# A change to a kernel

A Trainium2 kernel in Tile. Each change is traced through the code before it is run; then its result is given, and at the end why.

## The inputs

From the reference program:

~~~python
D_MODEL = 1024
BATCH = 1
SEQ = 256
DEPTH = 2
CTX_LEN = 256
GRID_W = 64
NORM_EPS = 1e-6
GDN_HEADS = 8
GDN_HEAD_DIM = 128
GDN_WIDTH = GDN_HEADS * GDN_HEAD_DIM
GDN_CHUNK = 64
QKV_CONV = 5
CMLP_GROUPS = 4
CMLP_CHUNK = 128
CMLP_WIDTH = 512
CMLP_GROUP_DIM = CMLP_WIDTH // CMLP_GROUPS
POOL_WINDOWS = (2, 4, 8, 16)
POOL_GROUPS = 4
POOL_WIDTH = 512
POOL_GROUP_DIM = POOL_WIDTH // POOL_GROUPS
N_BRANCH = 3
IN_SIZES = (GDN_WIDTH, GDN_WIDTH, GDN_WIDTH, GDN_WIDTH, 2 * GDN_HEADS, 2 * GDN_HEADS,
            CMLP_WIDTH, CMLP_WIDTH, POOL_WIDTH, N_BRANCH * D_MODEL)
IN_COLS = sum(IN_SIZES)
N_EXPERTS = 16
EXPERT_FF = 1024
EC_CAPACITY = 2
kernel_name = 'hybrid_gdn_cmlp_pool_ecmoe_dit'
~~~

The reference program's inputs, by name, type and shape:

~~~text
x: float32 [1, 256, 1024]
c: float32 [1, 1024]
ctx: float32 [1, 256, 1024]
c_ctx: float32 [1024]
w_ada: float32 [2, 1024, 6144]
b_ada: float32 [2, 6144]
norm1_w: float32 [2, 1024]
norm2_w: float32 [2, 1024]
w_in: float32 [2, 1024, 8736]
qkv_conv_w: float32 [2, 5, 3072]
gdn_a_log: float32 [2, 2, 8]
gdn_dt_bias: float32 [2, 2, 8]
gdn_norm_w: float32 [2, 128]
cmlp_ln_w: float32 [2, 512]
cmlp_ln_b: float32 [2, 512]
cmlp_w_s: float32 [2, 4, 128, 128]
cmlp_b_s: float32 [2, 4, 128]
pool_w: float32 [2, 4, 128, 128]
pool_scale: float32 [2, 512]
w_br_a: float32 [2, 1024, 1024]
w_br_b: float32 [2, 512, 1024]
w_br_c: float32 [2, 512, 1024]
w_out: float32 [2, 1024, 1024]
w_router: float32 [2, 1024, 16]
w_gate: float32 [2, 16, 1024, 1024]
w_up: float32 [2, 16, 1024, 1024]
w_down: float32 [2, 16, 1024, 1024]
final_norm_w: float32 [1024]
~~~

## The kernel

This version passes the check below. Parts that the changes do not touch are left out, as marked.

~~~python
import numpy as np
import concourse.bass as bass
from concourse import mybir
F32 = mybir.dt.float32
F32R = mybir.dt.float32r
U32 = mybir.dt.uint32
I32 = mybir.dt.int32
AF = mybir.ActivationFunctionType
ALU = mybir.AluOpType
AX = mybir.AxisListType
PSUM = bass.MemoryType.PSUM
DRAM = bass.MemoryType.DRAM
D = 1024
EPS = 1e-6
NH = 8
WINDOWS = (2, 4, 8, 16)
NE = 16
CAP = 32
BIG = 1e30
COL_Q, COL_K, COL_V, COL_Z = 0, 1024, 2048, 3072
COL_AB = 4096
COL_U, COL_VG, COL_P = 4128, 4640, 5152
COL_G = 5664
LEVELS = (1, 2, 4, 8, 16)
C_ID, C_ONE, C_CUM, C_NB, C_NM, C_IC, C_PX, C_IOTA, C_PCOL = 0, 128, 256, 512, 768, 1088, 1120, 1632, 1888
C_LEN = 1890
# ... lines 27 to 51 left out
        same = (r // (2 * b)) == (q // (2 * b))
# ... lines 53 to 90 left out
PAGE = 2048
PAGES = 25
UNIT = 32
class Tl:
    def __init__(s, prog, shape, dt, space, name, lim):
        s.prog, s.shape, s.dt, s.space, s.name, s.lim = prog, list(shape), dt, space, name, lim
        n = 1
        for d in shape[1:]:
            n *= d
        s.n = n
        s.size = -(-n // UNIT) * UNIT
        s.addr, s.alive, s.left, s.first, s.last = None, False, 0, None, None
        s.writes, s.reads, s.pe = [], [], None
# ... lines 104 to 119 left out
class Page:
    def __init__(s, i, dt, cls=None):
        s.i, s.dt, s.cls, s.tile = i, dt, cls, None
    def real(s, prog):
        if s.tile is None:
            s.tile = prog.pool.tile([128, PAGE], s.dt, tag=f"page{s.i}", bufs=1, name=f"page{s.i}")
        return s.tile
class View:
    def __init__(s, tile, chain=()):
        s.tile, s.chain = tile, chain
    def __getitem__(s, i):
        return View(s.tile, s.chain + ((0, i),))
    def rearrange(s, pat, /, **kw):
        return View(s.tile, s.chain + ((1, pat, kw),))
    def bitcast(s, dt):
        return View(s.tile, s.chain + ((2, dt),))
    def to_broadcast(s, sh):
        return View(s.tile, s.chain + ((3, sh),))
    def rows(s, off, dims):
        return View(s.tile, s.chain + ((4, off, dims),))
    def ap(s, addr):
# ... lines 141 to 153 left out
    def real(s):
        return s.ap(s.tile.addr)
# ... lines 156 to 158 left out
    def __init__(s, prog, eng):
        s.prog, s.eng = prog, eng
    def __getattr__(s, fn):
        return lambda *a, **k: s.prog.record(s.eng, fn, a, k)
# ... lines 163 to 179 left out
class Prog:
    def __init__(s, nc, pool, banks, limits):
        s.nc, s.pool, s.banks = nc, pool, banks
        s.probe = Page(0, F32).real(s)
        s.ops, s.bias, s.gate, s.win, s.limits = [], 0, 0, limits["window"], limits
        s.tensor, s.vector, s.scalar, s.gpsimd = (Eng(s, (e,)) for e in ("pe", "dve", "act", "pool"))
        s.sync = Eng(s, ("dma",))
        s.ad = Eng(s, ("act", "dve"))
        s.any = Eng(s, ("act", "dve", "pool"))
        s.av, s.vg = Eng(s, ("act", "dve")), Eng(s, ("dve", "pool"))
    def tile(s, shape, dt=F32, name="", lim=None):
        return View(Tl(s, shape, dt, "sbuf", name, lim))
    def bank(s, name="", lim="ps"):
        return View(Tl(s, [128, 512], F32, "psum", name, lim))
    def dram(s, ap, name=""):
        t = Tl(s, list(ap.shape), F32, "dram", name, None)
        t.addr = ap
        return View(t)
# ... lines 198 to 201 left out
        op.succ, op.tiles, op.deps = [], {}, set()
# ... lines 203 to 252 left out
        def free(ap):
            n = 1
            for d in tuple(ap.shape)[1:]:
                n *= d
            return n
        def views():
            for v in list(op.a) + list(op.k.values()):
                if not isinstance(v, View) and hasattr(v, "shape") and hasattr(v, "ap"):
                    yield v
# ... lines 262 to 281 left out
        rate = 1.92 if wide == 2 and not psum and op.fn in ("copy", "tensor_copy", "tensor_scalar", "scale") else 0.96
# ... lines 283 to 285 left out
    def order(s):
# ... lines 287 to 289 left out
        N = len(ops)
# ... lines 291 to 298 left out
        use = lambda t: ([("ps", 1)] if t.space == "psum" else [("sb", t.size)]) + (
            [(t.lim, 1)] if t.lim in s.limits else [])
        tiles = []
# ... lines 302 to 376 left out
        def release(t):
            t.alive = False
            for r, z in use(t):
                prof[r][front[0]:t.last + 1] -= z
            give(t, t.addr)
# ... lines 382 to 392 left out
        same = {"pe": 0.0, "act": 155.0, "dve": 130.0, "pool": 105.0, "dma": 1000.0}
# ... lines 394 to 398 left out
        def backlog(o, x):
            return sum(ops[y[1]].cost[o] for y in ready[o] if y < x and len(ops[y[1]].eng) == 1 and not started[y[1]])
# ... lines 401 to 405 left out
        while left:
# ... lines 407 to 423 left out
            for e in engines:
# ... lines 425 to 440 left out
                while queues:
# ... lines 442 to 450 left out
                    if started[op.i]:
                        continue
                    if len(op.eng) > 1 and any(
                            o != e and max(freeat[o], now) + op.cost[o] + backlog(o, x) < now + op.cost[e] for o in op.eng):
                        aside.append(x)
                        tries += 1
                        continue
                    if op.i - front[0] > op.win or front[0] < op.gate or not alloc(op):
                        aside.append(x)
                        tries += 1
# ... lines 461 to 502 left out
    def emit(s, out):
        eng = {"pe": s.nc.tensor, "act": s.nc.scalar, "dve": s.nc.vector, "pool": s.nc.gpsimd, "dma": s.nc.sync}
        r = lambda v: v.real() if isinstance(v, View) else v
        for op in out:
            a, k, fn = [r(v) for v in op.a], {n: r(v) for n, v in op.k.items()}, op.fn
            if fn == "copy":
                fn = "tensor_copy"
                if op.on == "act":
# ... lines 511 to 522 left out
XAT = 4
CALLS = (-2, -1)
EAT = 8
EARLY = 3
LATE = 600
ORDER = ((), (), (0, 1), (2, 3))
FILL = (3, 1, 1)
ROOM = dict(w=0, wa=4096)
EVERY = (0.6, 1.4)
NY = 2
WIN = (2000, 1200, 5000)
class Mix:
    def __init__(s, l, k, full):
        s.l, s.k, s.full = l, k, full
        s.off, s.qoff = 256 * k, 256 * k if l == 0 else 0
        s.ya = [None] * 4
class Net:
    def __init__(s, tc, t, out, dbg=None):
        s.tc, s.t, s.out = tc, t, out
    def act(s, out, in_, func, **kw):
        s.nc.scalar.activation(out, in_, func, **kw)
    def tt(s, out, a, b, op, eng=None):
        (eng or s.nc.vector).tensor_tensor(out, a, b, op=op)
    def mm(s, out, lhsT, rhs, start, stop, chk=True):
        s.nc.tensor.matmul(out, lhsT, rhs, start=start, stop=stop, skip_group_check=not chk)
    def bc_rows(s, ap, off, dims):
        if isinstance(ap, View):
            return ap.rows(off, dims)
        return bass.AP(tensor=ap.tensor, offset=ap.offset + off, ap=[[0, 128]] + dims)
    def mod_rows(s, l, k, c):
        return s.modd[l][c // 2].rows((64 * (c % 2) + k) * 512, [[32 * 512, 2], [1, 512]])
    def bank(s, name):
        return s.p.bank(name)
    def rsqrt(s, out, x, shape):
        V = s.nc.vector
        y = s.p.tile([128] + shape, F32, name="rq")
        p = s.p.tile([128] + shape, F32, name="rq")
        V.tensor_scalar(out.bitcast(I32), x.bitcast(I32), -0.5, float(0x5f3759df), op0=ALU.mult, op1=ALU.add)
        for _ in range(2):
            s.tt(y, out, out, ALU.mult)
            s.tt(y, y, x, ALU.mult)
            V.tensor_scalar(p, y, 0.375, -1.25, op0=ALU.mult, op1=ALU.add)
            s.tt(p, p, y, ALU.mult)
            V.scalar_tensor_tensor(out, p, 1.875, out, op0=ALU.add, op1=ALU.mult)
    def rms_scale(s, out, ss):
        v = s.p.tile([128, 2], F32, name="rm")
        s.nc.vector.tensor_scalar(v, ss, 1.0 / D, EPS, op0=ALU.mult, op1=ALU.add)
        s.rsqrt(out, v, [2])
    def run(s):
        tc, t = s.tc, s.t
        limits = dict(w=4, hi=5, wa=5, we=16, fill=0.92, window=800, spare=0, clock=4096 / 1.2, share=0.45, quad=4, room=ROOM)
        with tc.tile_pool(name="sb", bufs=1) as sb, tc.tile_pool(name="ps", bufs=1, space=PSUM) as ps, \
                tc.tile_pool(name="dram", bufs=1, space=DRAM) as dp, tc.manual_schedule():
            banks = [ps.tile([128, 512], F32, name=f"bank{i}") for i in range(8)]
            s.p = s.nc = Prog(tc.nc, sb, banks, limits)
            s.modd = [[s.p.dram(dp.tile([128, 512], F32, name=f"mod{l}{g}")) for g in range(3)] for l in range(2)]
            s.rowsd = [[s.p.dram(dp.tile([48, 256], F32, name=f"rows{l}{k}")) for k in range(2)] for l in range(2)]
            s.record()
            s.p.emit(s.p.order())
    def record(s):
        nc, t, p = s.nc, s.t, s.p
        craw = p.tile([128, 8, 2], F32, name="craw")
        nc.sync.dma_start(craw, t["cs"])
        s.cst = p.tile([128, C_LEN], F32, name="cst")
        nc.sync.dma_start(s.cst[:, 0:C_CUM], t["cst"][:, 0:C_CUM])
        c = s.cst
        s.ident = c[:, C_ID:C_ID + 128]
        s.ones = c[:, C_ONE:C_ONE + 128]
        s.cum = c[:, C_CUM:C_CUM + 256].rearrange("p (d i) -> p d i", d=2)
# ... lines 592 to 594 left out
        s.px = c[:, C_PX:C_PX + 512].rearrange("p (g i) -> p g i", g=4)
        s.iota = c[:, C_IOTA:C_IOTA + 256]
        s.pcol = c[:, C_PCOL:C_PCOL + 2]
        s.onesr = p.tile([16, 128], F32R, name="onesr")
        nc.vector.tensor_copy(s.onesr, s.ones[0:16, :])
        s.cs32 = p.tile([128, 8, 32], F32, name="cs32")
        nc.vector.memset(s.cs32, 0.0)
        cth = p.tile([128, 8, 2], F32, name="cth")
# ... lines 603 to 605 left out
        s.sel4 = p.tile([4, 4, 32], F32, name="sel4")
        nc.vector.tensor_copy(s.sel4, s.ident[0:4, 0:4, None].to_broadcast([4, 4, 32]))
        s.xs = [None, None]
        s.rows = [t["ctx"], t["x"]]
        s.xin = [p.tile([128, 2, D], F32, name="xin") for _ in range(2)]
        nc.sync.dma_start(s.xin[0], s.rows[0].rearrange("(t p) d -> p t d", p=128))
        s.small = {}
        for n, sh in (("n1", [128, 2, 8]), ("conv", [128, 2, 24, 5]), ("psc", [128, 2, 4]), ("wr", [128, 2, 8, 16]),
                      ("alog", [128, 2, 16]), ("dtb", [128, 2, 16]), ("gnw", [128, 2, 128])):
            s.small[n] = p.tile(sh, F32, name="sm_" + n)
        nc.sync.dma_start(s.small["n1"], t["n1"])
        s.A1 = p.tile([128, 2, 2, 8], F32, name="A1")
        s.B1 = p.tile([128, 2, 2, 8], F32, name="B1")
        s.later, s.calls, s.halves, s.shT, s.shw = [], 0, 0, {}, {}
        s.selA = p.tile([128, 2, 2], F32, name="selA")
        i4 = s.ident.rearrange("p (h a r) -> p h a r", h=2, a=2)
        s.tt(s.selA, i4[:, 0, :, 0:2], i4[:, 1, :, 0:2], ALU.add)
        for n, _ in enumerate(s.ada_in(0)):
            if n == EAT:
                s.mark = len(p.ops)
            if n == XAT:
                nc.sync.dma_start(s.xin[1], s.rows[1].rearrange("(t p) d -> p t d", p=128))
        p.bias = LATE
        nc.sync.dma_start(s.cst[:, C_CUM:C_LEN], t["cst"][:, C_CUM:C_LEN])
# ... lines 630 to 634 left out
        s.wr = p.tile([128, 2, 8, 32], F32, name="wr32")
# ... lines 636 to 640 left out
    def pump(s, every):
        s.calls += every
        while s.later and s.calls >= 1:
            s.calls -= 1
            win, s.p.win = s.p.win, 10 ** 9
            if next(s.later[0], None) is None:
                s.later.pop(0)
            s.p.win = win
    def flush(s):
        while s.later:
            s.pump(1)
    def layer(s, l):
# ... lines 653 to 656 left out
        s.hh = [p.tile([128, 2, 512], F32R, name="hh") for _ in range(4)]
        s.hl = [p.tile([128, 2, 512], F32R, name="hl") for _ in range(4)]
        hs = [s.norm_T(m) for m in ms]
        for m, h32 in zip(ms, hs):
            s.start(m, h32)
        s.later.append(s.ada(l, (1, 2)))
        if l == 0:
            s.later.append(s.ada_in(1))
        s.every, s.calls = EVERY[l], CALLS[l]
        s.gdn(l, ms, s.side(l, ms))
        s.flush()
# ... lines 668 to 675 left out
    def ada(s, l, groups):
        nc, t = s.nc, s.t
        for g in groups:
            ps = s.bank("ada")
            for kt in range(8):
                ws = []
                for a in range(2):
                    w = s.p.tile([128, 2, 512], F32, name="wada", lim="wa")
# ... lines 684 to 686 left out
                if kt == 0:
                    b = s.p.tile([4, 512], F32, name="bada")
# ... lines 689 to 694 left out
            mr = s.p.tile([128, 512], F32, name="mr")
            s.p.av.copy(mr, ps)
            nc.sync.dma_start(s.modd[l][g], mr)
            if g == 1:
                s.shift(l, mr)
    def shift(s, l, mr):
        nc = s.nc
        tp = s.bank("adaT")
        i4 = s.ident.rearrange("p (a h r) -> p a h r", a=2, h=2)[:, 1, :, 0:2]
        for q in range(4):
            s.mm(tp[:, 4 * q:4 * q + 4].rearrange("p (h r) -> p h r", h=2), mr[:, 128 * q:128 * q + 128], i4, True, True)
        s.shT[l] = s.p.tile([128, 2, 8], F32, name="shT")
        nc.vector.tensor_copy(s.shT[l].rearrange("p r (h q) -> p q h r", h=2), tp[:, 0:16].rearrange("p (q h r) -> p q h r", q=4, h=2))
        ps = s.bank("lgg")
        for r in range(2):
            for g in range(4):
                kt = 4 * r + g
                s.mm(ps[32 * g:32 * g + 32, 0:2], s.wr[:, l, kt, :], s.shT[l][:, :, kt], r == 0, r == 1)
        part = s.p.tile([128, 2], F32, name="shp")
        nc.vector.tensor_copy(part, ps[:, 0:2])
# ... lines 715 to 717 left out
        s.shw[l] = s.p.tile([128, 2, 16], F32, name="shw")
        nc.vector.tensor_copy(s.shw[l], out[:, 0:64].rearrange("p (r e) -> p r e", r=2)[:, :, 0:16])
    def ada_in(s, l):
        nc, t = s.nc, s.t
        for hf in range(2):
            ps = s.bank("ada")
            for kt in range(8):
                w = s.p.tile([128, 2, 512], F32, name="wada", lim="wa")
                nc.sync.dma_start(w, t["w_ada"][l, kt * 128:(kt + 1) * 128, 0:2048].rearrange("p (a f c) -> p a f c", a=2, f=2)[:, :, hf, :])
                if kt == 0:
                    b = s.p.tile([2, 512], F32, name="bada")
# ... lines 729 to 735 left out
            mr = s.p.tile([128, 512], F32, name="mr")
            s.p.av.copy(mr, ps)
            tp = s.bank("adaT")
            for q in range(4):
                s.mm(tp[:, 4 * q:4 * q + 4], mr[:, 128 * q:128 * q + 128], s.selA.rearrange("p a r -> p (a r)"), True, True)
            v = tp[:, 0:16].rearrange("p (q a r) -> p q a r", q=4, a=2)
            fs = slice(4 * hf, 4 * hf + 4)
            to = lambda a: a[:, l, :, fs].rearrange("p r q -> p q r")
            nc.vector.scalar_tensor_tensor(to(s.A1), v[:, :, 1, :], 1.0, s.small["n1"][:, l, fs, None].to_broadcast([128, 4, 2]),
                                           op0=ALU.add, op1=ALU.mult)
            nc.vector.tensor_copy(to(s.B1), v[:, :, 0, :])
    def wsplit(s, src, cols=256):
        nc = s.nc
        s.halves += 1
        early = s.halves % 2 == 1 and s.halves < 2 * EARLY
        if early:
            s.p.bias = s.mark - len(s.p.ops)
        w = s.p.tile([128, 4, cols], F32, name="w", lim="w")
        nc.sync.dma_start(w, src.rearrange("(k p) c -> p k c", p=128))
        hl = s.p.tile([128, 2, 4, cols], F32R, name="hl", lim="hi")
# ... lines 756 to 762 left out
    def block(s, x, kt):
        return x[kt] if len(x[0].tile.shape) == 2 else x[kt // 2][:, kt % 2, :]
    def proj(s, src, rng, xh=None, xl=None):
        s.pump(s.every)
        xh, xl = xh or s.hh, xl or s.hl
        n = rng.stop - rng.start
        w = [s.wsplit(src[512 * kh:512 * kh + 512, :]) for kh in range(src.shape[0] // 512)]
        units = []
        for u in range(n // 256):
            ps = s.bank("pj")
            v, bl = (ps[:, None, :], (u,)) if n == 512 else (ps.rearrange("p (b c) -> p b c", b=2), (0, 1))
            ops = [(b, 4 * kh + k, k, wt, xt) for kh, (hi, lo) in enumerate(w) for b in bl for k in range(4)
                   for wt, xt in ((hi, xh), (hi, xl), (lo, xh))]
            for z, (b, kt, k, wt, xt) in enumerate(ops):
                s.mm(v[:, b - bl[0], :], wt[:, k, 128 * b:128 * b + 128], s.block(xt, kt)[:, rng], z == 0,
                     z == len(ops) - 1, chk=False)
            units.append((v, slice(bl[0], bl[-1] + 1)))
        return units
    def proj_tok(s, src, offs, xh=None, xl=None):
        s.pump(s.every)
        xh, xl = xh or s.hh, xl or s.hl
        w = [s.wsplit(src[512 * kh:512 * kh + 512, :]) for kh in range(src.shape[0] // 512)]
        out = []
# ... lines 786 to 794 left out
    def start(s, m, h32):
        m.cl = s.p.tile([128, 2, 8, 16], F32, name="cl")
        s.decays(m.l, m.k, h32, m.cl)
    def gdn(s, l, ms, side):
        p = s.p
        Y, X = [], []
        for r in range(NY):
            Y.append(p.tile([128, 2, 2, 2, 128], F32, name="Y"))
            s.nc.gpsimd.memset(Y[r], 0.0)
            X.append(p.tile([128, 2, 2, 64], F32, name="X64"))
# ... lines 805 to 809 left out
        def keys():
            for j in range(4):
                qkv[j] = {}
                yield from s.heads_in(l, j, ms, qkv[j])
                for z in ORDER[j]:
                    zs[z] = s.heads_z(l, z, full)
                    yield 1
# ... lines 817 to 839 left out
    def norm_T(s, m):
        nc, l, k = s.nc, m.l, m.k
        x = s.xin[k] if l == 0 else s.p.tile([128, 2, D], F32, name="xin")
        ss = s.p.tile([128, 2], F32, name="ss")
        xr = x if l == 0 else s.xs[k]
        h32 = s.p.tile([128, 8, 256], F32, name="h32")
# ... lines 846 to 848 left out
        rs = s.p.tile([128, 2], F32, name="rstd")
# ... lines 850 to 865 left out
    def decays(s, l, k, h32, cl):
        nc = s.nc
        V = nc.vector
        w = s.p.tile([128, 8, 32], F32, name="wab")
# ... lines 870 to 872 left out
        T = lambda n: s.p.tile([128, 2, 16], F32, name=n)
# ... lines 874 to 888 left out
        V.tensor_scalar(den, e, 2.0, None, op0=ALU.add)
# ... lines 890 to 897 left out
        V.tensor_scalar(y, y, 0.0, None, op0=ALU.max)
        V.tensor_scalar(pl, pl, 2.0, None, op0=ALU.mult)
        s.tt(pl, pl, y, ALU.add)
        ea = s.p.tile([128, 16], F32, name="ea")
        s.act(ea, s.small["alog"][:, l, :], AF.Exp)
        V.tensor_scalar(ea, ea, -1.0, None, op0=ALU.mult)
        g = s.p.tile([128, 2, 16], F32, name="g")
# ... lines 905 to 923 left out
        rw = s.p.tile([128, 256], F32, name="rw")
        V.tensor_copy(rw[0:48, :], tp[0:48, 0:256])
        nc.sync.dma_start(s.rowsd[l][k], rw[0:48, :])
    def cols32(s, name, ws, xs):
        ps = s.bank(name + "g")
        for r in range(2):
            for g in range(4):
                s.mm(ps[32 * g:32 * g + 32, 0:256], ws[4 * r + g], xs[4 * r + g], r == 0, r == 1)
        part = s.p.tile([128, 256], F32, name=name + "p")
        s.p.av.copy(part, ps[:, 0:256])
        out = s.bank(name)
        for i in range(2):
            s.mm(out[:, 32 * i:32 * i + 32], part[:, 128 * i:128 * i + 128], s.identc, True, True)
        return out
    def conv_silu(s, l, units, blk, out):
        cw = s.small["conv"]
        eng = s.nc.vector
        for v, bs in units:
            nb, n = (bs.stop - bs.start, out.tile.shape[2])
            raw = s.p.tile([128, nb, n], F32, name="raw")
            s.act(raw, v, AF.Copy)
            for b in range(nb):
                st = lambda a: a.rearrange("p (s t) -> p s t", t=256)
                acc, c, x = s.p.tile([128, n], F32, name="acc"), cw[:, l, blk + bs.start + b, :], st(raw[:, b, :])
# ... lines 948 to 953 left out
                th = s.p.tile([128, n], F32, name="th")
                s.act(th, acc, AF.Tanh, scale=0.5)
                eng.scalar_tensor_tensor(out[:, bs.start + b, :], th, 1.0, acc, op0=ALU.add, op1=ALU.mult)
    def to_tokens(s, src, off, name):
        ps = s.bank(name).rearrange("p (t h c) -> p t h c", t=2, h=2)
        for i in range(2):
            for h in range(2):
                s.nc.tensor.transpose(ps[:, i, h, :], src[:, h, off + 128 * i:off + 128 * i + 128], s.ident)
        return ps
    def norms(s, src, n):
        S = n // 256
        q2 = s.p.tile([128, 2, n], F32, name="q2")
# ... lines 966 to 972 left out
        part = s.p.tile([128, 128 * S], F32, name="ssp")
# ... lines 974 to 977 left out
        out = s.p.tile([128, S, 2, 2], F32, name="ssq")
# ... lines 979 to 981 left out
    def heads_in(s, l, j, ms, out):
# ... lines 983 to 986 left out
        kf = s.p.tile([128, 2, 512], F32, name="kf")
# ... lines 988 to 990 left out
        vf = s.p.tile([128, 2, 512], F32, name="vf")
        s.conv_silu(l, s.proj(col(COL_V), al), 16 + 2 * j, vf)
        vts = []
        for m in ms:
            vts.append(s.p.tile([128, 2, 2, 128], F32, name="vt"))
            s.act(vts[-1], s.to_tokens(vf, m.off, "vp"), AF.Copy)
        yield 1
        qT = s.p.tile([128, 2, qs.stop - qs.start], F32, name="qT")
# ... lines 999 to 1003 left out
    def keys(s, m, kf):
        nc = s.nc
        kp = s.to_tokens(kf, m.off, "kp")
        ss = s.p.tile([128, 2, 2], F32, name="ssk")
        for i in range(2):
            for h in range(2):
                sq = s.p.tile([128, 128], F32, name="sq")
                s.act(sq, kp[:, i, h, :], AF.Square, accum_out=ss[:, i, h:h + 1])
        rk = s.p.tile([128, 2, 2], F32, name="rk")
        nc.vector.tensor_scalar(ss, ss, 4.0 * EPS, None, op0=ALU.add)
        s.rsqrt(rk, ss, [2, 2])
        kt = s.p.tile([128, 2, 2, 128], F32, name="kt")
# ... lines 1016 to 1022 left out
        kT = s.p.tile([128, 2, 256], F32, name="kT")
        s.act(kT, kps, AF.Copy)
        return kt, kT
    def heads_solve(s, m, j, qkv, slot):
        nc, l, k, full, cl = s.nc, m.l, m.k, m.full, m.cl
        V, G = nc.vector, nc.gpsimd
# ... lines 1029 to 1031 left out
        MT = s.p.tile([128, 2, 2, 2, 128], F32, name="MT")
        attn = qt = None
        if full:
            attn = s.p.tile([128, 2, 2, 2, 128], F32, name="attn")
            qt = s.p.tile([128, 2, 2, 2, 128], F32, name="qt")
        for i in range(2):
            ts = slice(128 * i, 128 * i + 128)
            R = []
            for kind in range(3):
                r = None
                if full or kind != 1:
                    r = s.p.tile(B4, F32, name="R")
# ... lines 1044 to 1051 left out
            E = s.p.tile(B4, F32, name="E")
# ... lines 1053 to 1056 left out
            Eb = s.p.tile(B4, F32, name="Eb")
# ... lines 1058 to 1062 left out
        Y = s.inverse(MT, *slot)
        return Y, attn, qt
    def col(s, cl, j):
        return lambda i, kind: cl[:, i, kind, 4 * j:4 * j + 4].rearrange("p (d h) -> p d h", d=2)
    def heads_scan(s, m, j, qkv, sol, S):
        nc, k, full, cl = s.nc, m.k, m.full, m.cl
        V, G = nc.vector, nc.gpsimd
# ... lines 1070 to 1074 left out
        if full:
            o = s.p.tile(B4, F32, name="o")
        for n in range(2):
            vb = s.p.tile(B4, F32, name="vb")
            kd = s.p.tile(B4, F32, name="kd")
# ... lines 1080 to 1100 left out
            vn = s.p.tile(B4, F32, name="vn")
# ... lines 1102 to 1121 left out
            S2 = s.p.tile(B4, F32, name="S")
            if S is None:
                V.tensor_copy(S2, sp2)
            else:
                sd = s.p.tile(B4, F32, name="sd")
# ... lines 1127 to 1130 left out
            S = S2
        return o, S
    def heads_z(s, l, j, ms):
        B4 = [128, 2, 2, 128]
        out = []
        for zv in s.proj_tok(s.t["w_in"][l][:, COL_Z + 256 * j:COL_Z + 256 * j + 256], [m.off for m in ms]):
            zv = zv.rearrange("p t (h c) -> p t h c", h=2)
            zs = s.p.tile(B4, F32, name="zs")
            s.act(zs, zv, AF.Tanh, scale=0.5)
            s.nc.vector.scalar_tensor_tensor(zs, zs, 1.0, zv, op0=ALU.add, op1=ALU.mult)
            s.tt(zs, zs, s.small["gnw"][:, l, None, None, :].to_broadcast(B4), ALU.mult, s.nc.gpsimd)
            out.append(zs)
        return out
    def heads_out(s, m, j, o, sq4, zs):
        nc = s.nc
        V, G = nc.vector, nc.gpsimd
        B4 = [128, 2, 2, 128]
        osq = s.p.tile(B4, F32, name="osq")
        s.tt(osq, o, o, ALU.mult, G)
        so = s.p.tile([128, 2, 2], F32, name="so")
        V.reduce_sum(so, osq, axis=AX.X)
        V.scalar_tensor_tensor(so, so, 1.0 / 128, sq4, op0=ALU.mult, op1=ALU.add)
        ro = s.p.tile([128, 2, 2], F32, name="ro")
# ... lines 1154 to 1156 left out
        yp = s.bank("yp").rearrange("p (h c) -> p h c", h=2)
# ... lines 1158 to 1160 left out
        m.ya[j] = s.p.tile([128, 2, 256], F32, name="ya")
        s.act(m.ya[j], yp, AF.Copy)
    def inverse(s, MT, Y, XF):
        nc = s.nc
        V, G = nc.vector, nc.gpsimd
        C5 = [128, 2, 2, 2, 32]
        Q = [slice(32 * q, 32 * q + 32) for q in range(4)]
        def cps(name):
            return s.bank(name)[:, 0:256].rearrange("p (t d h c) -> p t d h c", t=2, d=2, h=2)
        units = [(i, d, h) for i in range(2) for d in range(2) for h in range(2)]
        X = YT = None
        for lv in range(5):
# ... lines 1173 to 1177 left out
            Pn = s.p.tile(C5, F32, name="Pn")
            for i in range(2):
                s.tt(Pn[:, i], pp[:, i], s.nm[:, lv, :, None, :].to_broadcast([128, 2, 2, 32]), ALU.mult)
            X2 = s.p.tile(C5, F32, name="Xc")
# ... lines 1182 to 1190 left out
            X = X2
            YT = s.p.tile(C5, F32, name="Yc")
# ... lines 1193 to 1207 left out
        Pn = s.p.tile([128, 2, 2, 32], F32, name="P32")
# ... lines 1209 to 1223 left out
        H = (slice(0, 64), slice(64, 128))
# ... lines 1225 to 1228 left out
        Pn = s.p.tile([128, 2, 2, 64], F32, name="P64")
# ... lines 1230 to 1237 left out
    def chunk_mlp(s, l, ms, rng, yb):
        nc, t = s.nc, s.t
        V, G = nc.vector, nc.gpsimd
        win = t["w_in"][l]
        lnw = s.p.tile([128, 512], F32, name="lnw")
        nc.sync.dma_start(lnw, s.bc_rows(t["lnw"], 512 * l, [[1, 512]]))
        lnb = s.p.tile([128, 512], F32, name="lnb")
        nc.sync.dma_start(lnb, s.bc_rows(t["lnb"], 512 * l, [[1, 512]]))
        wsb = s.p.tile([128, 4, 128], F32, name="wsb")
        nc.sync.dma_start(wsb, t["ws"][:, l])
        bsb = s.p.tile([128, 512], F32, name="bsb")
        nc.sync.dma_start(bsb, s.bc_rows(t["bs"], 512 * l, [[1, 512]]))
        vgs = [s.p.tile([128, 2, 512], F32, name="vg") for m in ms]
# ... lines 1251 to 1254 left out
        for vg in vgs:
            mv = s.p.tile([128, 2, 2], F32, name="mv")
            for i in range(2):
                bn = s.p.tile([128, 6], F32, name="bn")
                V.bn_stats(bn, vg[:, i, :])
                V.bn_aggr(mv[:, i, :], bn)
            rs = s.p.tile([128, 2], F32, name="lnr")
            ve = s.p.tile([128, 2], F32, name="ve")
# ... lines 1263 to 1268 left out
        for c in range(2):
            ug = s.p.tile([128, 2, rng.stop - rng.start], F32, name="ug")
# ... lines 1271 to 1273 left out
            for z, vg in enumerate(vgs):
# ... lines 1275 to 1279 left out
                mx = s.p.tile([128, 2, 2, 128], F32, name="mx")
# ... lines 1281 to 1284 left out
    def pooling(s, l, ms, yc):
        nc, t = s.nc, s.t
        win = t["w_in"][l]
        pwb = s.p.tile([128, 4, 128], F32, name="pwb")
        nc.sync.dma_start(pwb, t["pw"][:, l])
        pts = [s.p.tile([128, 2, 512], F32, name="pt") for m in ms]
# ... lines 1291 to 1294 left out
        for z, (m, p) in enumerate(zip(ms, pts)):
            for c in range(2):
                if m.k == 0:
                    pm = s.p.tile([128, 2, 2, 256], F32, name="pm")
                    nc.sync.dma_start(pm, t["pctx"][:, :, 2 * c:2 * c + 2, :])
                pp = s.bank("pool").rearrange("p (g c) -> p g c", g=2)
                for g in range(2):
                    gg = 2 * c + g
                    gs = slice(128 * gg, 128 * gg + 128)
                    if m.k == 0:
                        for i in range(2):
# ... lines 1306 to 1309 left out
                pl = s.p.tile([128, 2, 256], F32, name="pl")
# ... lines 1311 to 1316 left out
    def split_x(s, src, name):
        hi, lo = [], []
        if src[0].tile.n > 512:
            src = [x[:, b, :] for x in src for b in range(2)]
        for x in src:
            sh = [128, 512] if x.tile.n > 512 else list(x.tile.shape)
            hi.append(s.p.tile(sh, F32R, name=name + "h"))
            lo.append(s.p.tile(sh, F32R, name=name + "l"))
            s.p.av.copy(hi[-1], x)
            s.tt(lo[-1], x, hi[-1].bitcast(F32), ALU.subtract, s.p.vg)
        return hi, lo
    def side(s, l, ms):
        t, V = s.t, s.nc.vector
        win = t["w_in"][l]
        ms = [m for m in ms if m.full]
        rng = slice(ms[0].off, 512)
        n = rng.stop - rng.start
        al = slice(0, n)
        gate = lambda br, c: s.proj(win[:, COL_G + 1024 * br + 256 * c:COL_G + 1024 * br + 256 * c + 256], rng)
        new = lambda name: s.p.tile([128, 2, n], F32, name=name)
# ... lines 1337 to 1341 left out
        for c in range(4):
# ... lines 1343 to 1359 left out
            yield 1
        for z, m in enumerate(ms):
            m.ts = slice(256 * z, 256 * z + 256)
            m.mg, m.ga = mg, ga
    def merge(s, m):
        l, k, nc, t = m.l, m.k, s.nc, s.t
        V = nc.vector
        if s.xs[k] is None:
            s.xs[k] = s.p.tile([128, 2, D], F32, name="xs")
            nc.sync.dma_start(s.xs[k], s.rows[k].rearrange("(t p) d -> p t d", p=128))
        x = s.xs[k]
        row = lambda name, ap: (lambda r: (nc.sync.dma_start(r, ap), r)[1])(s.p.tile([128, D], F32, name=name))
        g1 = row("g1", s.mod_rows(l, k, 2))
        V.tensor_scalar(g1, g1, 0.5, None, op0=ALU.mult)
        A2, n2 = row("A2", s.mod_rows(l, k, 4)), row("n2", s.bc_rows(t["n2"], l * D, [[1, D]]))
        V.scalar_tensor_tensor(A2, A2, 1.0, n2, op0=ALU.add, op1=ALU.mult)
        m.h = s.p.tile([128, 2, D], F32, name="h2")
        m.ss = s.p.tile([128, 2, 4], F32, name="ss2")
# ... lines 1378 to 1380 left out
        for c in range(4):
            (v, _), = s.proj(t["w_br_a"][l][:, 256 * c:256 * c + 256], slice(0, 256), *ya)
            gs, mc = m.ga[c][:, :, m.ts], m.mg[c][:, :, m.ts]
            V.scalar_tensor_tensor(gs, gs, 1.0, v, op0=ALU.add, op1=ALU.mult)
            y = s.p.tile([128, 2, 256], F32, name="mgs")
# ... lines 1386 to 1388 left out
        for c in range(4):
            v, = s.proj_tok(t["w_out"][l][:, 256 * c:256 * c + 256], (0,), mh, ml)
            cs = slice(256 * c, 256 * c + 256)
            tm = s.p.tile([128, 2, 256], F32, name="tm")
            s.tt(tm, v, g1[:, None, cs].to_broadcast([128, 2, 256]), ALU.mult)
            s.tt(x[:, :, cs], x[:, :, cs], tm, ALU.add, s.p.vg if c < 3 else V)
            sq = s.p.tile([128, 2, 256], F32, name="sq2")
            for i in range(2):
                s.act(sq[:, i, :], x[:, i, cs], AF.Square, accum_out=m.ss[:, i, c:c + 1])
            s.tt(m.h[:, :, cs], x[:, :, cs], A2[:, None, cs].to_broadcast([128, 2, 256]), ALU.mult, s.p.vg if c < 3 else V)
            hT = s.p.tile([128, 2, 256], F32, name="h2T")
            ps = s.bank("h2T").rearrange("p (a b) -> p a b", a=2)
            for a in range(2):
                for i in range(2):
                    kt = 2 * c + a
                    nc.tensor.transpose(ps[:, a, 128 * i:128 * i + 128], m.h[:, i, 128 * kt:128 * kt + 128], s.ident)
            s.p.av.copy(hT, ps)
            m.hT.append(hT)
    def route(s, m, XT, so):
        nc, t, l, k, h = s.nc, s.t, m.l, m.k, m.h
        V, G = nc.vector, nc.gpsimd
        if True:
            ss = s.p.tile([128, 2], F32, name="ss3")
            V.reduce_sum(ss, m.ss, axis=AX.X)
            rs = s.p.tile([128, 2], F32, name="rs2")
            s.rms_scale(rs, ss)
            lp = s.cols32("lg", [s.wr[:, l, kt, :] for kt in range(8)], [m.hT[kt // 2][:, kt % 2, :] for kt in range(8)])
            lg = s.p.tile([128, 2, 16], F32, name="lgs")
            for i in range(2):
                V.scalar_tensor_tensor(lg[:, i, :], lp[:, 32 * i:32 * i + 16], rs[:, i:i + 1], s.shw[l][:, k, :], op0=ALU.mult, op1=ALU.add)
            hh = [s.p.tile([128, D], F32R, name="h2h") for _ in range(2)]
            hl = [s.p.tile([128, D], F32R, name="h2l") for _ in range(2)]
            mx = s.p.tile([128, 2], F32, name="mx")
            V.reduce_max(mx, lg, axis=AX.X)
            V.tensor_scalar(mx, mx, -1.0, None, op0=ALU.mult)
            af = s.p.tile([128, 2, 16], F32, name="af")
            sm = s.p.tile([128, 2], F32, name="sm")
# ... lines 1426 to 1430 left out
            for i in range(2):
                nc.tensor.transpose(tp[0:16, 128 * i:128 * i + 128], af[:, i, :], s.ident)
            aT = s.p.tile([16, 2, 256], F32, name="aT")
            V.tensor_copy(aT[:, 0, :], tp[0:16, 0:256])
            tw = s.p.tile([16, CAP], F32, name="tw")
            ti = s.p.tile([16, CAP], U32, name="ti")
            for r in range(CAP // 8):
                e8 = slice(8 * r, 8 * r + 8)
                a, b = aT[:, r % 2, :], aT[:, (r + 1) % 2, :]
                V.max(tw[:, e8], a)
                V.max_index(ti[:, e8], tw[:, e8], a)
                if r < CAP // 8 - 1:
                    V.match_replace(b, tw[:, e8], a, -1.0)
            tf = s.p.tile([16, CAP], F32, name="tf")
            V.tensor_copy(tf, ti)
            for i in range(2):
                s.act(hh[i], h[:, i, :], AF.Copy, scale=rs[:, i:i + 1])
                V.scalar_tensor_tensor(hl[i], h[:, i, :], rs[:, i:i + 1], hh[i].bitcast(F32), op0=ALU.mult, op1=ALU.subtract)
            bd = s.p.tile([16, NE, CAP], F32R, name="bd")
            s.tt(bd, tf[:, None, :].to_broadcast([16, NE, CAP]),
                 s.ident[0:16, 0:16, None].to_broadcast([16, NE, CAP]), ALU.mult)
            ip = s.bank("idx")
            s.mm(ip, s.onesr, bd.rearrange("p e c -> p (e c)"), True, True)
            P = s.p.tile([128, 2, NE * CAP], F32R, name="P")
            for i in range(2):
                V.tensor_scalar(P[:, i, :], ip, s.pcol[:, i:i + 1], None, op0=ALU.is_equal)
            cp = s.bank("colT")
            for q in range(4):
                r = slice(32 * q, 32 * q + 32)
                s.mm(cp[r, 0:4], tf, s.ident[0:16, q:16:4], True, True)
                s.mm(cp[r, 4:8], tw, s.ident[0:16, q:16:4], True, True)
            ct = s.p.tile([128, 8], F32, name="ct")
            V.tensor_copy(ct, cp[:, 0:8])
            PT = s.p.tile([128, 4, 256], F32, name=f"PT{k}")
            for g in range(4):
                V.tensor_scalar(PT[:, g, :], s.iota, ct[:, g:g + 1], ct[:, 4 + g:5 + g], op0=ALU.is_equal, op1=ALU.mult)
            for kt in range(8):
                xp = s.bank("xg")
                ks = slice(128 * kt, 128 * kt + 128)
                for i in range(2):
                    s.mm(xp, hh[i][:, ks], P[:, i, :], i == 0, False)
                    s.mm(xp, hl[i][:, ks], P[:, i, :], False, i == 1)
                xv = xp.rearrange("p (e c) -> p e c", e=NE)
                sh = s.shT[l][:, k, kt:kt + 1]
                if kt % 2:
                    s.act(XT[kt][:, :, so:so + CAP], xv, AF.Identity, bias=sh)
                else:
                    V.tensor_scalar(XT[kt][:, :, so:so + CAP], xv, sh, None, op0=ALU.add)
        return PT
    def moe_start(s, l, streams):
        n = len(streams)
        XT = [s.p.tile([128, NE, CAP * n], F32, name="XT") for _ in range(8)]
        return dict(l=l, streams=streams, XT=XT, PT=[], g2=[])
    def moe_route(s, r, m):
        l, k = m.l, m.k
        r["PT"].append(s.route(m, r["XT"], CAP * len(r["PT"])))
        g = s.p.tile([128, D], F32, name=f"g2{k}")
        s.nc.sync.dma_start(g, s.mod_rows(l, k, 5))
        r["g2"].append(g)
    def moe(s, r):
        nc, t = s.nc, s.t
        l, streams, XT, PT, g2 = r["l"], r["streams"], r["XT"], r["PT"], r["g2"]
        n = len(streams)
        ns = CAP * n
        xs = [s.xs[k] for k in streams]
        last = l == 1
        for e in range(NE):
            s.expert(l, e, n, ns, XT, g2)
            if e % 4 == 3:
                for z, k in enumerate(streams):
                    for i in range(2):
                        for dh in range(2):
                            ds = slice(512 * dh, 512 * dh + 512)
                            cb = s.bank("cmb")
                            s.mm(cb, PT[z][:, e // 4, 128 * i:128 * i + 128], s.yst[z][:, ds], True, True)
                            s.tt(xs[z][:, i, ds], xs[z][:, i, ds], cb, ALU.add)
        if last:
            s.final(xs[0])
    def final(s, x):
        nc = s.nc
        fw = s.p.tile([128, D], F32, name="fw")
        nc.sync.dma_start(fw, s.bc_rows(s.t["fnw"], 0, [[1, D]]))
        o = s.p.tile([128, 2, D], F32, name="fo")
        sq = s.p.tile([128, 2, D], F32, name="sq2")
        ss = s.p.tile([128, 2, 2], F32, name="ssf")
        for i in range(2):
            for h in range(2):
                cs = slice(512 * h, 512 * h + 512)
                s.act(sq[:, i, cs], x[:, i, cs], AF.Square, accum_out=ss[:, i, h:h + 1])
                s.tt(o[:, i, cs], x[:, i, cs], fw[:, cs], ALU.mult, nc.gpsimd)
        s2 = s.p.tile([128, 2], F32, name="ssf")
        nc.vector.reduce_sum(s2, ss, axis=AX.X)
        rs = s.p.tile([128, 2], F32, name="rsf")
        s.rms_scale(rs, s2)
        for i in range(2):
            s.p.ad.scale(o[:, i, :], o[:, i, :], rs[:, i:i + 1])
            nc.sync.dma_start(s.out[128 * i:128 * i + 128, :], o[:, i, :])
    def wexp(s, src):
        w = s.p.tile([128, 2, D], F32, name="we", lim="we")
        s.nc.sync.dma_start(w, src.rearrange("(k p) c -> p k c", p=128))
        return w
    def expert(s, l, e, n, ns, XT, g2):
        nc, t = s.nc, s.t
        V = nc.vector
        if e % 4 == 0:
            s.yst = [s.p.tile([128, D], F32, name="yst") for z in range(n)]
        wg, wu, wd = t["w_gate"][l, e], t["w_up"][l, e], t["w_down"][l, e]
        hid = s.p.tile([128, 512], F32, name="hid")
        sg = s.p.tile([128, 512], F32, name="sg")
        if n == 2:
            ga, up = s.bank("ga"), s.bank("up")
        else:
            ga = up = s.bank("gu")
        for kk in range(4):
            a = s.wexp(wg[256 * kk:256 * kk + 256, :])
            b = s.wexp(wu[256 * kk:256 * kk + 256, :])
            for q in range(2):
                kt = 2 * kk + q
                for z, (w, ps) in enumerate(((a, ga), (b, up))):
                    for hf in range(2):
                        r = 64 * hf if n == 2 else 64 * z + 32 * hf
                        s.mm(ps[r:r + ns, :], XT[kt][:, e, :], w[:, q, 512 * hf:512 * hf + 512], kt == 0, kt == 7)
        r = slice(0, 128) if n == 2 else slice(64, 128)
        s.act(sg[r], ga[0:r.stop - r.start], AF.Silu)
        s.tt(hid[r], sg[r], up[r], ALU.mult)
        m = r.stop - r.start
        tp = s.bank("hT")[:, 0:4 * m].rearrange("p (c m) -> p c m", c=4)
        for c in range(4):
            nc.tensor.transpose(tp[:, c, :], hid[r, 128 * c:128 * c + 128], s.ident[r, r])
        hT = s.p.tile([128, 4, 2, ns], F32, name="hT")
        V.tensor_copy(hT.rearrange("p c h s -> p c (h s)"), tp)
        yp = s.bank("yp")
        nq = 2 if n == 2 else 4
        w = D // nq
        for kk in range(4):
            a = s.wexp(wd[256 * kk:256 * kk + 256, :])
            for q in range(2):
                ft = 2 * kk + q
                for dq in range(nq):
                    s.mm(yp[ns * dq:ns * dq + ns, 0:w], hT[:, ft % 4, ft // 4, :], a[:, q, w * dq:w * dq + w],
                         ft == 0, ft == 7)
        ro = 32 * (e % 4)
        for z in range(n):
            for dq in range(nq):
                r, cs = slice(ns * dq + 32 * z, ns * dq + 32 * z + 32), slice(w * dq, w * dq + w)
                s.tt(s.yst[z][ro:ro + 32, cs], yp[r, 0:w], g2[z][r, cs], ALU.mult)
def build(tc, t, out):
    Net(tc, t, out).run()
def kernel(**inputs):
    import concourse.bacc as _bacc
    import concourse.tile as _tile
    from concourse.bass_utils import run_bass_kernel_spmd as _run
    nc = _bacc.Bacc("TRN2", target_bir_lowering=False, num_devices=1)
    arrays, t = {}, {}
    for name, a in _layouts(inputs).items():
        arrays[f"in_{name}_dram"] = a
        t[name] = nc.dram_tensor(f"in_{name}_dram", a.shape, mybir.dt.from_np(a.dtype), kind="ExternalInput").ap()
    out = nc.dram_tensor("out_0_dram", (256, D), F32, kind="ExternalOutput").ap()
    with _tile.TileContext(nc) as tc:
        build(tc, t, out)
    r = _run(nc, [arrays], core_ids=[0])
    return np.asarray(r.results[0]["out_0_dram"]).reshape(1, 256, D)
~~~

## The check

Each version is built for the chip and then run in the instruction-level simulator with its race detector on. The run must end, and the outputs must be finite and agree with the reference within bounds. A version can fail by a data race, a semaphore race, a deadlock, NaN or inf, wrong values, a read of memory that it has not written, or a refusal by the build. The simulator fills memory that was never written with NaN and refuses most reads of bytes that still belong to an earlier tile. Tile gives a tile its slot at its first write; tiles of one tag take their slots in the order in which the code first writes them, while other ready work may be reordered; a deadlock over slots is found when the kernel is built. The race detector takes semaphore waits and drains, with what follows from them, as order. Queue order serves between TensorE's matmuls and transposes, except in the row-tile case below; on another engine it does not order a compute instruction's write after an earlier compute instruction's read, whatever the distance. It also counts as data races, when nothing orders them, two engines on one PSUM bank and 32-partition quadrant, reads included; two matmuls from different row tiles of one tiling mode into one bank and quadrant; and two Pool instructions in which different Q7 cores both read or both write the same 16 partitions, the cores being counted from each operand's start partition. A wait on an engine's compute instruction covers its earlier compute instructions. Most reads of SBUF or PSUM bytes last written under another tensor's name are refused, padding included.

## Change 1, to the kernel above

~~~diff
--- before.py
+++ after.py
@@ -616,7 +616,7 @@
         nc.sync.dma_start(s.small["n1"], t["n1"])
         s.A1 = p.tile([128, 2, 2, 8], F32, name="A1")
         s.B1 = p.tile([128, 2, 2, 8], F32, name="B1")
-        s.later, s.calls, s.halves, s.shT, s.shw = [], 0, 0, {}, {}
+        s.later, s.calls, s.halves, s.shT, s.shw, s.PL = [], 0, 0, {}, {}, {}
         s.selA = p.tile([128, 2, 2], F32, name="selA")
         i4 = s.ident.rearrange("p (h a r) -> p h a r", h=2, a=2)
         s.tt(s.selA, i4[:, 0, :, 0:2], i4[:, 1, :, 0:2], ALU.add)
@@ -1459,11 +1459,15 @@
                 r = slice(32 * q, 32 * q + 32)
                 s.mm(cp[r, 0:4], tf, s.ident[0:16, q:16:4], True, True)
                 s.mm(cp[r, 4:8], tw, s.ident[0:16, q:16:4], True, True)
-            ct = s.p.tile([128, 8], F32, name="ct")
-            V.tensor_copy(ct, cp[:, 0:8])
+                s.mm(cp[r, 8:9], tf, s.ident[0:16, 15:16], True, True)
+                s.mm(cp[r, 9:10], tw, s.ident[0:16, 15:16], True, True)
+            ct = s.p.tile([128, 10], F32, name="ct")
+            V.tensor_copy(ct, cp[:, 0:10])
             PT = s.p.tile([128, 4, 256], F32, name=f"PT{k}")
             for g in range(4):
                 V.tensor_scalar(PT[:, g, :], s.iota, ct[:, g:g + 1], ct[:, 4 + g:5 + g], op0=ALU.is_equal, op1=ALU.mult)
+            s.PL[k] = s.p.tile([128, 256], F32, name=f"PL{k}")
+            V.tensor_scalar(s.PL[k], s.iota, ct[:, 8:9], ct[:, 9:10], op0=ALU.is_equal, op1=ALU.mult)
             for kt in range(8):
                 xp = s.bank("xg")
                 ks = slice(128 * kt, 128 * kt + 128)
@@ -1494,16 +1498,36 @@
         ns = CAP * n
         xs = [s.xs[k] for k in streams]
         last = l == 1
+        w = 512 if n == 2 else 256
+        gq = s.p.tile([128, w], F32, name="gq")
+        for q in range(4):
+            r, z, dq = slice(32 * q, 32 * q + 32), q % n, q // n
+            s.p.any.copy(gq[r, :], g2[z][r, w * dq:w * dq + w])
         for e in range(NE):
-            s.expert(l, e, n, ns, XT, g2)
-            if e % 4 == 3:
-                for z, k in enumerate(streams):
+            yp = s.expert(l, e, n, ns, XT)
+            if e < NE - 1:
+                for z in range(n):
+                    for dq in range(4 // n):
+                        r, cs = slice(ns * dq + 32 * z, ns * dq + 32 * z + 32), slice(w * dq, w * dq + w)
+                        ro = 32 * (e % 4)
+                        s.tt(s.yst[z][ro:ro + 32, cs], yp[r, 0:w], g2[z][r, cs], ALU.mult)
+            if e % 4 == 3 and e < NE - 1 or e == NE - 2:
+                rows = slice(0, 32 * (e % 4) + 32)
+                for z in range(n):
                     for i in range(2):
                         for dh in range(2):
                             ds = slice(512 * dh, 512 * dh + 512)
                             cb = s.bank("cmb")
-                            s.mm(cb, PT[z][:, e // 4, 128 * i:128 * i + 128], s.yst[z][:, ds], True, True)
+                            s.mm(cb, PT[z][rows, e // 4, 128 * i:128 * i + 128], s.yst[z][rows, ds], True, True)
                             s.tt(xs[z][:, i, ds], xs[z][:, i, ds], cb, ALU.add)
+        yl = s.p.tile([128, w], F32, name="yl")
+        s.tt(yl, yp[:, 0:w], gq, ALU.mult)
+        for i in range(2):
+            for q in range(4):
+                r, z, ds = slice(32 * q, 32 * q + 32), q % n, slice(w * (q // n), w * (q // n) + w)
+                cb = s.bank("cmb")
+                s.mm(cb[:, 0:w], s.PL[streams[z]][r, 128 * i:128 * i + 128], yl[r, :], True, True)
+                s.tt(xs[z][:, i, ds], xs[z][:, i, ds], cb[:, 0:w], ALU.add)
         if last:
             s.final(xs[0])
     def final(s, x):
@@ -1529,7 +1553,7 @@
         w = s.p.tile([128, 2, D], F32, name="we", lim="we")
         s.nc.sync.dma_start(w, src.rearrange("(k p) c -> p k c", p=128))
         return w
-    def expert(s, l, e, n, ns, XT, g2):
+    def expert(s, l, e, n, ns, XT):
         nc, t = s.nc, s.t
         V = nc.vector
         if e % 4 == 0:
@@ -1569,11 +1593,7 @@
                 for dq in range(nq):
                     s.mm(yp[ns * dq:ns * dq + ns, 0:w], hT[:, ft % 4, ft // 4, :], a[:, q, w * dq:w * dq + w],
                          ft == 0, ft == 7)
-        ro = 32 * (e % 4)
-        for z in range(n):
-            for dq in range(nq):
-                r, cs = slice(ns * dq + 32 * z, ns * dq + 32 * z + 32), slice(w * dq, w * dq + w)
-                s.tt(s.yst[z][ro:ro + 32, cs], yp[r, 0:w], g2[z][r, cs], ALU.mult)
+        return yp
 def build(tc, t, out):
     Net(tc, t, out).run()
 def kernel(**inputs):
~~~

### Trace

1. The hunks in order.
- `record`: adds the dict `s.PL`.
- `route`: two more matmuls per `q` into bank `colT`, columns 8 and 9; `ct` grows to [128, 10]; a new tile `PL{k}` [128, 256] is written on VectorE.
- `moe`: new tile `gq` [128, w]; the gate multiply moves here for e < 15; the combine runs at e = 3, 7, 11, 14 over `rows`; new tile `yl` and eight further `cmb` banks handle expert 15.
- `expert`: loses `g2` and the multiply, returns `yp`.

2. Layout of `cp` before the change. `s.mm(cp[r, 0:4], tf, s.ident[0:16, q:16:4], True, True)` gives out[c, g] = tf[q + 4g, c] at partition 32q + c. So `PT[32q + c, g, :]` belongs to expert 4g + q, slot c, which matches `ro = 32 * (e % 4)` and `e // 4`.

3. New columns. `s.ident[0:16, 15:16]` selects row 15, so cp[32q + c, 8] = tf[15, c] and cp[32q + c, 9] = tw[15, c] for q = 0..3. All 128 partitions of columns 8 and 9 are written. Does `start=True` on these matmuls damage columns 0:8? The Trainium skill, PSUM — Partial Sum Buffer, states that a first matmul clears the written-bits of its bank and quadrants, not the data. Each of the four matmuls per quadrant is a whole group and overwrites, so nothing accumulates. All have K = 16 from partition 0, one row tile, so TensorE queue order serves. The operands are F32 tiles in SBUF with one moving column, and the output starts at 0, 32, 64 or 96.

4. `V.tensor_copy(ct, cp[:, 0:10])` reads only written columns. `s.PL[k]` takes two F32 pointer scalars, `ct[:, 8:9]` and `ct[:, 9:10]`, same dtype, partition 0 like `s.iota`. PL[32q + c, t] equals tw[15, c] where t = tf[15, c], repeated in each quadrant. Is `s.PL[k]` overwritten by layer 1 before layer 0 uses it? Recording is sequential Python: `moe` looks up `s.PL[streams[z]]` while recording, and each call of `route` makes a new `Tl`. The route of layer 1 needs `s.xs[k]` after the layer 0 `moe`, so layer 0 holds its own view.

5. Layout of `yp`. With n = 2: ns = 64, nq = 2, w = 512; `yp[ns*dq : ns*dq+ns]` puts dq = 0 at 0:64 and dq = 1 at 64:128, stream z at offset 32z. Quadrant q therefore holds z = q % 2, dq = q // 2. With n = 1: ns = 32, nq = 4, w = 256; quadrant q holds dq = q, z = 0. Both match `z, dq = q % n, q // n`, `4 // n` equals `nq`, and the new `w` equals `D // nq`.

6. `gq`. For n = 2: q = 0 copies `g2[0][0:32, 0:512]`, q = 1 `g2[1][32:64, 0:512]`, q = 2 `g2[0][64:96, 512:1024]`, q = 3 `g2[1][96:128, 512:1024]`. These are the same rows and columns as the old `g2[z][r, cs]` for that quadrant. `g2` is written by the DMA in `moe_route`. All of `gq` is written before `yl` reads it.

7. Engine of the `gq` copies. `s.p.any` allows ScalarE, VectorE or Pool, all SBUF to SBUF, so Pool is legal. Can two of them race on Pool? The check counts cores from each operand's start partition, and the conflict needs different cores on the same 16 partitions. The four copies touch disjoint quadrants on both sides, so no pair shares partitions. The other Pool work near them (`s.p.vg` in `merge`, `final`) touches other logical tiles, but on full partitions from 0, so against the copies that start at 32, 64 and 96 different cores can meet the same 16 partitions, and the order of such a pair is not traced here; where an address is reused depends on `alloc` and `give`, which are left out. The Pool branch of `emit` turns `copy` into `tensor_copy` in the printed lines.

8. Moved multiply. For e = 0, n = 2: z = 0, dq = 0 reads `yp[0:32]`, writes `yst[0][0:32, 0:512]`; z = 1, dq = 1 reads `yp[96:128]`, writes `yst[1][0:32, 512:1024]`. For e = 14, ro = 64. The instruction has one PSUM input and one SBUF input, so the two-SBUF-input quadrant rule does not apply. It is recorded straight after `expert` returns, the same position as before. `s.yst` is still renewed at e % 4 == 0.

9. Combine condition. `and` binds tighter than `or`: true at e = 3, 7, 11 (rows 0:128) and e = 14 (rows 0:96); false at 15. At e = 14, `yst` rows 0:32, 32:64, 64:96 were written by experts 12, 13, 14 over all 1024 columns. Rows 96:128 are never written, and `s.yst[z][rows, ds]` stops at 96, so the NaN fill is never read. `PT[z][0:96, 3, ...]` covers the same experts. K = 96 from partition 0 on both operands; each matmul has its own bank.

10. `yl`. `yp` still names the bank of expert 15 after the loop. For n = 1 columns 0:256 of all four quadrants are written, for n = 2 columns 0:512; `yp[:, 0:w]` reads just that. VectorE is the only reader of that bank.

11. Final combine. `s.PL[...][r, 128i:128i+128]` and `yl[r, :]` both start at partition 32q, K = 32, M = 128, N = w ≤ 512. The Trainium skill, TensorE: Matmul & The Clock Gate, gives row positions 0/32/64/96 taken from the operand start partitions, so q = 3 is a listed position. Values: out[t, d] = Σ_c PL[c, t]·yl[32q + c, d], added to `xs[z][:, i, ds]`. For n = 2 the pairs (z, ds) are (0, 0:512), (1, 0:512), (0, 512:1024), (1, 512:1024); for n = 1 four 256-wide pieces. Each column of each stream receives expert 15 once.

12. Do different row tiles meet in one bank? These are four row tiles, and each writes all four quadrants. `cb = s.bank("cmb")` is called inside the q loop, so each matmul has its own logical bank. Eight are requested per call and physical banks get reused. A bank is released only after its last user, the VectorE add that reads `cb[:, 0:w]`. That add waits on the matmul, and the next matmul into the same `bank{i}` tile overwrites bytes in columns 0:w that the add read, so Tile places a semaphore wait from the add. The two matmuls are then ordered through semaphores. A previous tenant of other shape is likewise read by VectorE or ScalarE before release, and Tile serialises two engines on one bank.

13. Space. New tiles per partition: two `PL` at 1 KiB, `gq` and `yl` at 2 KiB each, against 25 pages of 2048 words. The live total depends on the allocator, left out, and cannot be formed. `gq` is recorded early, and `PL` lives through `moe`, beside `PT`. The only PSUM banks added are the short final ones.

14. Weighing. No fault follows from the printed lines. The riskiest new access is the row-tiled write in step 11, closed by `cb = s.bank("cmb")` inside the q loop; next is the partial `yst`, closed by `rows`. Remaining risk lies in the unseen allocator and scheduler. The version is expected to pass.

Verdict before the run: it passes the check (chance of passing: 80 in 100).

### Result

The version passed the check.

## Why change 1 passed

A near version failed with a data race:

~~~text
PsumBankConflict: PSUM bank conflict (core 0): PE WRITE(bank0_65) and the earlier PE WRITE(bank0_65) both use PSUM bank 0, partitions 0-31, and nothing orders them: the earlier instruction is PE instruction #14240 and engine PE is only synchronized with PE instructions through #14239. PSUM collision: two Tensor Engine matmuls from different row tiles (stationary operands at SBUF partitions 0 and 32, tiling mode 32x128) write the same PSUM bank quadrant (partitions 0-127 and 0-127) without ordering. The PE array runs different row tiles of one tiling mode concurrently; on trn2 this is NRT error 1004 (PSUM_COLLISION) at 4 or more fp32 columns per matmul and silently wrong sums at 1-2 columns.
[cut]
~~~

From that version to this one:

~~~diff
--- before.py
+++ after.py
@@ -1524,11 +1524,9 @@
         s.tt(yl, yp[:, 0:w], gq, ALU.mult)
         for i in range(2):
-            for h in range(0, 4, 512 // w):
+            for q in range(4):
+                r, z, ds = slice(32 * q, 32 * q + 32), q % n, slice(w * (q // n), w * (q // n) + w)
                 cb = s.bank("cmb")
-                for q in range(h, h + 512 // w):
-                    r, z, dq = slice(32 * q, 32 * q + 32), q % n, q // n
-                    s.mm(cb[:, w * (q - h):w * (q - h) + w], s.PL[streams[z]][r, 128 * i:128 * i + 128], yl[r, :], True, True)
-                z, ds = h % n, slice(w * (h // n), w * (h // n) + 512)
-                s.tt(xs[z][:, i, ds], xs[z][:, i, ds], cb, ALU.add)
+                s.mm(cb[:, 0:w], s.PL[streams[z]][r, 128 * i:128 * i + 128], yl[r, :], True, True)
+                s.tt(xs[z][:, i, ds], xs[z][:, i, ds], cb[:, 0:w], ALU.add)
         if last:
             s.final(xs[0])
~~~

The exposed place is the final combine for expert 15. Its operands `s.PL[streams[z]][r, ...]` and `yl[r, :]` start at partition 32q with K = 32, so q = 0..3 are four row tiles, and each writes output partitions 0-127. The deciding rule is in the message and in the Trainium skill, PSUM — Partial Sum Buffer: TensorE writes from different row tiles of one tiling mode must not meet unordered in one bank and quadrant, and queue order does not order them. The two agree.

The near version called `s.bank("cmb")` once per `h` and looped over `range(h, h + 512 // w)`. With n = 1, w = 256, that is two matmuls per bank: q = 0 into columns 0:256, q = 1 into 256:512. This likely is the reported pair, #14240 and a later matmul, with stationary operands at partitions 0 and 32 in `bank0_65`. Disjoint columns did not protect them.

Here `cb = s.bank("cmb")` stands inside `for q in range(4)`, so each bank takes one matmul. A bank returns only after the VectorE add has read `cb[:, 0:w]`, so the next matmul into that bank waits on that add. The `rows` slice keeps the unwritten `yst` rows 96:128 unread. Behaviour on the chip: not run.

The trace in hindsight. Step 12 decided it: it named the row-tile hazard and closed it with `cb = s.bank("cmb")` inside the q loop; the near version has that line too, but outside its q loop. Steps 7 and 13 rested on the left-out `alloc` and `give` and said so; step 12 assumed release after the last reader, though the lines that call `release` are left out, and step 7 saw only part of `emit`. The pass settles, for the simulator, that the new tiles fit, that bank reuse is ordered, that the `gq` copies do not race, and that the build accepts row position 96 and K = 96.

To carry over. When a change adds matmuls whose operands start at different 32-partition positions, check that no two from different positions in one tiling mode write one PSUM bank and quadrant without a semaphore wait or an explicit drain between them; separate columns of the bank do not help.
